# A change to a kernel

A Trainium2 kernel in Tile for eight cores. Each change is traced through the code before it is run; then its result is given, and at the end why.

## The inputs

From the reference program:

~~~python
D_MODEL = 2048
BATCH = 1
SEQ = 256
DEPTH = 1
BW = D_MODEL // 4
N_BRANCH = 3
HG_HEADS = 4
HG_DIM = BW // HG_HEADS
HG_CHUNK = 16
S5_GROUP = 16
S5_GROUPS = BW // S5_GROUP
S5_STATE = 64
DT_MIN = 0.001
DT_MAX = 0.1
SB_HEADS = 4
SB_DIM = BW // SB_HEADS
SB_BLOCK = 128
D_FF = 256 * ((8 * D_MODEL // 3 + 255) // 256)
CONV_W = 3
EPS = 1e-6
IN_COLS = 8 * BW + N_BRANCH * D_MODEL
kernel_name = "hybrid_hgrn2_s5_stickbreak_block"
_drawn_inputs = setup_float32
def setup_float32(seed: int = 0) -> dict:
    key = jax.random.key(0)
    ks = jax.random.split(key, 24)
    f32 = jnp.float32
    nrm = lambda k, shape, s: jax.random.normal(k, shape, f32) * s
    gain = lambda k, shape: 1.0 + 0.02 * jax.random.normal(k, shape, f32)
    return {
        "x": nrm(ks[0], (BATCH, SEQ, D_MODEL), 1.0),
        "w_in": nrm(ks[1], (DEPTH, D_MODEL, IN_COLS), D_MODEL ** -0.5),
        "norm_mix_g": gain(ks[2], (DEPTH, D_MODEL)),
        "hg_lb_logits": nrm(ks[3], (DEPTH, BW), 0.1),
        "hg_norm_g": gain(ks[4], (DEPTH, BW)),
        "s5_a_re": -0.5 + nrm(ks[5], (DEPTH, S5_GROUPS, S5_STATE), 0.01),
        "s5_a_im": math.pi * jnp.arange(S5_STATE, dtype=f32) + nrm(ks[6], (DEPTH, S5_GROUPS, S5_STATE), 0.01),
        "s5_b_re": nrm(ks[7], (DEPTH, S5_GROUPS, S5_STATE, S5_GROUP), (2 * S5_GROUP) ** -0.5),
        "s5_b_im": nrm(ks[8], (DEPTH, S5_GROUPS, S5_STATE, S5_GROUP), (2 * S5_GROUP) ** -0.5),
        "s5_c_re": nrm(ks[9], (DEPTH, S5_GROUPS, S5_GROUP, S5_STATE), (2 * S5_STATE) ** -0.5),
        "s5_c_im": nrm(ks[10], (DEPTH, S5_GROUPS, S5_GROUP, S5_STATE), (2 * S5_STATE) ** -0.5),
        "s5_d": nrm(ks[11], (DEPTH, BW), 1.0),
        "s5_log_dt": jax.random.uniform(ks[12], (DEPTH, S5_GROUPS), f32, math.log(DT_MIN), math.log(DT_MAX)),
        "s5_w_glu": nrm(ks[13], (DEPTH, BW, 2 * BW), BW ** -0.5),
        "sb_q_g": gain(ks[14], (DEPTH, SB_DIM)),
        "sb_k_g": gain(ks[15], (DEPTH, SB_DIM)),
        "w_branch": nrm(ks[16], (DEPTH, N_BRANCH, BW, D_MODEL), BW ** -0.5),
        "w_out": nrm(ks[17], (DEPTH, D_MODEL, D_MODEL), D_MODEL ** -0.5),
        "norm_ffn_g": gain(ks[18], (DEPTH, D_MODEL)),
        "w_up": nrm(ks[19], (DEPTH, D_MODEL, 2 * D_FF), D_MODEL ** -0.5),
        "conv_w": nrm(ks[20], (DEPTH, CONV_W, 2 * D_FF), CONV_W ** -0.5),
        "w_down": nrm(ks[21], (DEPTH, D_FF, D_MODEL), D_FF ** -0.5),
    }
def setup_float32(seed=0):
    import zlib
    import numpy as np
    out = dict(_drawn_inputs(seed))
    spreads = {}
    factors = {'norm_mix_g': 3.145,
     'hg_norm_g': 8.0,
     's5_a_re': 64.0,
     's5_a_im': 45.656,
     's5_b_re': 64.0,
     's5_b_im': 63.28,
     's5_c_re': 63.4,
     's5_c_im': 64.0,
     's5_log_dt': 46.64,
     'sb_q_g': 24.622,
     'sb_k_g': 26.676,
     'norm_ffn_g': 11.202}
    for name, (base, spread) in spreads.items():
        noise = np.random.default_rng([zlib.crc32(name.encode()), seed]).standard_normal(out[name].shape)
        drawn = base * np.exp(spread * noise) if base else spread * noise
        out[name] = __import__('jax').numpy.asarray(drawn.astype(out[name].dtype))
    for name, factor in factors.items():
        out[name] = (out[name] * factor).astype(out[name].dtype)
    return out
def setup_inputs():
    return {k: jnp.asarray(v).astype(jnp.bfloat16) for k, v in setup_float32(0).items()}
~~~

## The kernel

This version passes the check below. Parts that the changes do not touch are left out, as marked.

~~~python
import math
import ml_dtypes
import numpy as np
import concourse.bass as bass
import concourse.tile as tile
from concourse import mybir
F32 = mybir.dt.float32
BF = mybir.dt.bfloat16
AF = mybir.ActivationFunctionType
OP = mybir.AluOpType
ALL8 = ("core_a", "core_b", "hbm")
HEADS = ("core_a", "core_b")
# ... lines 13 to 30 left out
def _tables():
    b = ml_dtypes.bfloat16
    ident = np.eye(128, dtype=np.float32)
# ... lines 34 to 36 left out
    for h in LEVELS:
        same = (s // (2 * h)) == (t // (2 * h))
        masks.append(same & ((s % (2 * h)) < h) & ((t % (2 * h)) >= h))
        late = ((t % (2 * h)) >= h) & ((s % (2 * h)) >= h) & (s <= t)
# ... lines 41 to 49 left out
    gm = np.zeros((128, 2, 4), np.float32)
# ... lines 51 to 57 left out
    bfc = np.concatenate([masks, spans, strict, tri], axis=1).astype(b)
# ... lines 59 to 61 left out
def kernel(tc, ins, outs):
# ... lines 63 to 65 left out
    PE, ACT, DVE, POOL, SP = nc.tensor, nc.scalar, nc.vector, nc.gpsimd, nc.sync
    bfa_np, bfc_np, f32c_np, jt_np = _tables()
    bfa_d = nc.inline_tensor(bfa_np, name="bfa")
    bfc_d = nc.inline_tensor(bfc_np, name="bfc")
    f32c_d = nc.inline_tensor(f32c_np, name="f32c")
    jt_d = nc.inline_tensor(jt_np, name="jt")
    after = mybir.DependencyInfo(mybir.DependencyClass.Sync, mybir.DependencyReason.DATA)
    later = mybir.DependencyInfo(mybir.DependencyClass.NoSync, mybir.DependencyReason.DATA)
    def order(first, second):
        tc.add_manual_dep(second.ins, first.ins.name, later, reason="issue order")
    table_now, table_users = [None], []
    def table(name):
        p = ACT.preload_act_table_set(name)
        for u in table_users + table_now:
            if u is not None:
                order(u, p)
        table_users.clear()
        table_now[0] = p
    def act(*a, **k):
        i = ACT.activation(*a, **k)
        order(table_now[0], i)
        table_users.append(i)
        return i
    LOGEXP, TRIG, SILU = "natural_log_exp_and_others", "trig_and_small", "silu_and_others"
    pid = nc.partition_id()
# ... lines 91 to 93 left out
    with ExitStack() as es:
        W = es.enter_context(tc.sbuf_pool(name="w", bufs=1))
        S = es.enter_context(tc.sbuf_pool(name="s", bufs=1))
        PS = es.enter_context(tc.psum_pool(name="ps", bufs=6))
        PG = es.enter_context(tc.psum_pool(name="pg", bufs=2))
        def ps(dt=F32, n=512):
            return PS.tile([128, n], dt, name="ps", tag="ps")
        def pg(dt=F32, n=512):
            return PG.tile([128, n], dt, name="pg", tag="pg")
        def sm(name, n=2):
            return S.tile([128, n], F32, name=name)
        def allgather(dst, src, pat, stream):
            with tc.collective(replica_groups=G, shared_outs=[dst], sems=1, stream=stream) as cc:
                (recv,) = cc.sems
                inc = cc.remote_dma_broadcast_einops(dst, src, remote_sem=recv, repeat=pat)
                cc.wait_inc(recv, inc, acquire=[dst])
# ... lines 110 to 114 left out
        chain, hold = [], [None]
        def wdma(dst, src, depth=3):
            i = SP.dma_start(out=dst, in_=src)
            if hold[0] is not None:
                tc.add_manual_dep(i.ins, hold[0].ins.name, after, reason="after the exchange")
                hold[0] = None
            if len(chain) >= depth:
                tc.add_manual_dep(i.ins, chain[-depth].ins.name, after, reason="bounded prefetch")
            chain.append(i)
            return i
# ... lines 125 to 128 left out
        def keep_warm(n):
            pw = pg()
            for _ in range(n):
                PE.matmul(pw[:], lhsT=wrm[:, 0:128], rhs=wrm[:], start=True, stop=True)
# ... lines 133 to 136 left out
        prow2 = W.tile([40, 128], BF, name="prow2")
# ... lines 138 to 140 left out
        ident_t = W.tile([128, 128], BF, name="ident")
        ident = ident_t[:]
# ... lines 143 to 157 left out
        def load_pj(k, n, depth):
            wdma(
                w_pj[:, k : k + n],
                w_in[0, 128 * k : 128 * k + 128 * n, bass.ds(pid * 512, 512)].rearrange("(k p) c -> p k c", p=128),
# ... lines 162 to 168 left out
            load_pj(k, 2, 5)
        w_su = W.tile([128, 16, 64], BF, name="w_su")
# ... lines 171 to 181 stand in the diff
        for ri, nm in ((0, "s5_c_re"), (1, "s5_c_im")):
            POOL.dma_start(out=c_sb[:, ri], in_=ins[nm][0].rearrange("g c n -> (g c) n"))
        POOL.dma_start(out=prow[0:1, 0:64], in_=ins["s5_d"][:, :])
        prm(1, ins["sb_q_g"][:, :])
        prm(2, ins["sb_k_g"][:, :])
        prm(3, ins["hg_norm_g"][:, :])
        identf = W.tile([128, 128], F32, name="identf")
        identf_t, identf = identf, identf[:]
        POOL.tensor_copy(identf, ident)
        jt = W.tile([128, 1], F32, name="jt")
        POOL.dma_start(out=jt[:], in_=jt_d[bass.ds(j, 1)].rearrange("a p c -> (a p) c"))
        w_ga = [W.tile([128, 16, 256], BF, name=f"w_ga{b}", tag=f"w_ga{b}") for b in range(3)]
        def load_gate(b, lo=0, hi=4):
            for q2 in range(lo, hi):
                wdma(
                    w_ga[b][:, 4 * q2 : 4 * q2 + 4],
                    w_in[0, 512 * q2 : 512 * q2 + 512, bass.ds(4096 + b * 2048 + pid * 256, 256)].rearrange("(k p) c -> p k c", p=128),
                )
# ... lines 200 to 205 stand in the diff
        mixg = mixg_t[:]
        prm_s, prm_t, epsb, cs1 = sm("prm_s", 4), sm("prm_t", 4), sm("epsb", 1), sm("cs1", 4)
        lr, li = prm_s[:, 0:2], prm_s[:, 2:4]
        dskip, qgain, kgain, hgain = (prm_t[:, i : i + 1] for i in range(4))
        dtt, mag, th, tau, rnd, ss2, rstd, gq = (sm(n) for n in ("dtt", "mag", "th", "tau", "rnd", "ss2", "rstd", "gq"))
        nr, ni, den, rden, zr, zi, tmp, t2, t3 = (sm(n) for n in ("nr", "ni", "den", "rden", "zr", "zi", "tmp", "t2", "t3"))
        ss = sm("ss", 4)
        MAGIC = 12582912.0
        DVE.memset(epsb[:], EPS)
        gate_state = dict(n=0, tiles={})
        def gates(n):
            for _ in range(n):
# ... lines 218 to 232 stand in the diff
            DVE.tensor_tensor(
                gtt[:, b],
                gate_state["tiles"][b][:].rearrange("p (c t) -> p c t", c=2),
                rsb[:].unsqueeze(1).to_broadcast([128, 2, 256]),
                OP.mult,
            )
        def sigmoid_a(dst, src):
            DVE.tensor_scalar(dst, src, -1.0, 40.0, OP.mult, OP.min)
            act(dst, dst, AF.Exp)
        def sigmoid_b(dst):
            act(dst, dst, AF.Ln, bias=1.0)
            act(dst, dst, AF.Exp, scale=-1.0)
        if True:
# ... lines 246 to 273 left out
            def proj(q4):
                for h in range(4):
                    for k in range(4 * q4, 4 * q4 + 4):
                        PE.matmul(
# ... lines 278 to 282 left out
                            skip_group_check=True,
# ... lines 284 to 330 left out
            table(TRIG)
            DVE.tensor_scalar(rr, turns, MAGIC, MAGIC, OP.add, OP.subtract)
            DVE.tensor_tensor(turns, turns, rr, OP.subtract)
            cs = S.tile([128, 2, 2, 256], BF, name="cs", tag="cs")
            DVE.tensor_copy(cs1[:].rearrange("p (a b) -> p a b", a=2), turns[:, :, :, 1])
            act(cs1[:], cs1[:], AF.Sin, scale=2 * math.pi)
            act(cs[:], turns, AF.Sin, scale=2 * math.pi)
            table(LOGEXP)
            proj(1)
            proj(2)
# ... lines 341 to 346 stand in the diff
            DVE.tensor_scalar(nr[:], nr[:], -1.0, None, OP.add)
            DVE.tensor_tensor(t2[:], ni[:], li, OP.mult)
# ... lines 349 to 351 left out
            DVE.tensor_tensor(zr[:], zr[:], t2[:], OP.add)
            DVE.tensor_tensor(zi[:], zi[:], t3[:], OP.subtract)
            DVE.tensor_tensor(zr[:], zr[:], rden[:], OP.mult)
            DVE.tensor_tensor(zi[:], zi[:], rden[:], OP.mult)
            bb = S.tile([128, 2, 2, 16], F32, name="bb")
            btm = S.tile([128, 2, 2, 16], F32, name="btm")
            zrb = zr[:].unsqueeze(2).to_broadcast([128, 2, 16])
            zib = zi[:].unsqueeze(2).to_broadcast([128, 2, 16])
            DVE.tensor_tensor(bb[:, 0], b_sb[:, 0], zrb, OP.mult)
            DVE.tensor_tensor(btm[:, 0], b_sb[:, 1], zib, OP.mult)
            DVE.tensor_tensor(bb[:, 1], b_sb[:, 1], zrb, OP.mult)
# ... lines 363 to 379 stand in the diff
                    ce[:, ri],
                    c_sb[:, ri].unsqueeze(1).to_broadcast([64, 4, 64]),
                    gmc.unsqueeze(2).to_broadcast([64, 4, 64]),
                    OP.mult,
                )
            rb = S.tile([128, 512], F32, name="rb")
# ... lines 386 to 392 stand in the diff
                    snd[:, 2 * h : 2 * h + 4 : 2],
                    pj[h // 2][:].rearrange("p (h t) -> p h t", h=2),
                    rsb[:].unsqueeze(1).to_broadcast([128, 2, 256]),
                    OP.mult,
# ... lines 397 to 402 stand in the diff
            p_su = ps()
            for k in range(16):
                PE.matmul(p_su[0:64, 0:256], lhsT=w_su[:, k], rhs=hT[:, k], start=(k == 0), stop=(k == 15))
            pb = ps(BF, 1024)
            for ri in range(2):
                for i in range(2):
                    PE.transpose(pb[0:64, (2 * ri + i) * 128 : (2 * ri + i) * 128 + 128], be[:, ri, i].rearrange("p g c -> p (g c)"), ident)
            bT = S.tile([64, 2, 2, 128], BF, name="bT")
            DVE.tensor_copy(bT[:].rearrange("p a b c -> p (a b c)"), pb[0:64, 0:512])
            pc = ps(BF, 1024)
            for ri in range(2):
                for i in range(2):
                    PE.transpose(
                        pc[:, (2 * ri + i) * 64 : (2 * ri + i) * 64 + 64], ce[:, ri, 2 * i : 2 * i + 2].rearrange("p g n -> p (g n)"), ident[0:64, 0:64]
                    )
            PE.transpose(pc[:, 512:516], prow[:], ident[0:4, 0:4])
            cT = S.tile([128, 3, 2, 64], BF, name="cT")
            DVE.tensor_copy(cT[:, 0].rearrange("p b c -> p (b c)"), pc[:, 0:128])
            DVE.tensor_scalar(cT[:, 1].rearrange("p b c -> p (b c)"), pc[:, 0:128], -1.0, None, OP.mult)
            DVE.tensor_scalar(cT[:, 2].rearrange("p b c -> p (b c)"), pc[:, 128:256], -1.0, None, OP.mult)
            DVE.tensor_copy(prm_t[:], pc[:, 512:516])
            ddiag = S.tile([64, 64], BF, name="ddiag")
            DVE.tensor_scalar(ddiag[:], ident[0:64, 0:64], dskip[0:64], None, OP.mult)
# ... lines 426 to 431 stand in the diff
            for i in range(2):
                PE.matmul(p_Q[:, 256 * i : 256 * i + 256], lhsT=bT[:, 1, i], rhs=uT[:], start=True, stop=True)
            s5t = W.tile([128, 8, 512], BF, name="s5t", tag="x_sb")
            Pb, Qb, m1, m2, m3, m4, vr, vi = (s5t[:, i] for i in range(8))
            ACT.copy(Pb, p_P[:])
            ACT.copy(Qb, p_Q[:])
            cosT = cs[:, 0].rearrange("p a t -> p (a t)")
            sinT = cs[:, 1].rearrange("p a t -> p (a t)")
            DVE.tensor_tensor(m1, Pb, cosT, OP.mult)
            DVE.tensor_tensor(m4, Pb, sinT, OP.mult)
            DVE.tensor_tensor(m2, Qb, sinT, OP.mult)
            DVE.tensor_tensor(m3, Qb, cosT, OP.mult)
            DVE.tensor_tensor(vr, m1, m2, OP.add)
            DVE.tensor_tensor(vi, m3, m4, OP.subtract)
# ... lines 446 to 458 stand in the diff
            w_glu = W.tile([64, 8, 2, 128], BF, name="w_glu")
            for gu in range(2):
                wdma(
                    w_glu[:, :, gu],
                    ins["s5_w_glu"][0, :, bass.ds(gu * 512 + hd * 128, 128)].rearrange("(r p) c -> p r c", p=64),
                )
            w_br = W.tile([128, 12, 256], BF, name="w_br")
            for q3 in (2, 0, 1):
                wdma(w_br[:, 4 * q3 : 4 * q3 + 4], ins["w_branch"][0].rearrange("b (k p) c -> p (b k) c", p=128)[:, 4 * q3 : 4 * q3 + 4])
            xcol = W.tile([128, 2, 256], BF, name="xcol")
# ... lines 469 to 472 left out
            w_up = [W.tile([128, 16, n], BF, name=f"w_up{b}") for b, n in enumerate((512, 960))]
# ... lines 474 to 484 left out
            ACT.activation(qks[:, 0:128], rv[:, 5, 0:128], AF.Square)
            act(lf[:], lf[:], AF.Exp, scale=-1.0)
            ACT.activation(qks[:, 128:384], rv[:, 6, :], AF.Square)
            act(lf[:], lf[:], AF.Ln, bias=1.0)
            ls = S.tile([128, 256], F32, name="ls")
            lhl = S.tile([128, 2, 256], BF, name="lhl")
            DVE.scalar_tensor_tensor(ls[:], rv[:, 1, :], 0.0, lf[:], OP.min, OP.subtract)
            DVE.tensor_copy(lhl[:, 0], ls[:])
            DVE.tensor_tensor(lhl[:, 1], ls[:], lhl[:, 0], OP.subtract)
            lg = S.tile([128, 128], F32, name="lg")
# ... lines 495 to 501 stand in the diff
            p_r = ps()
            PE.matmul(p_r[:, 0:384], lhsT=ones, rhs=qks[:], start=True, stop=True)
            qkr = S.tile([128, 384], F32, name="qkr", tag="sb2")
            act(qkr[:], p_r[:, 0:384], AF.Ln, scale=1.0 / 128, bias=epsb[:])
            gates(4)
            p_lt = ps(BF, 1024)
            for a in range(4):
                PE.transpose(p_lt[:, 128 * a : 128 * a + 128], lhl[:, a // 2, 128 * (a % 2) : 128 * (a % 2) + 128], ident)
# ... lines 510 to 542 stand in the diff
                for v in range(2):
# ... lines 544 to 563 stand in the diff
            DVE.tensor_tensor(KF[:, 0:4], Fb[:, 0:4], kbb.to_broadcast([128, 4, 128]), OP.mult)
            DVE.tensor_tensor(QF[:, 0:4], Fb[:, 0:4], qbb.to_broadcast([128, 4, 128]), OP.mult)
            p_z = ps()
            for h in range(2):
                PE.matmul(p_z[:, 128 * h : 128 * h + 128], lhsT=qkh[:, 128 + 128 * h : 256 + 128 * h], rhs=qkh[:, 0:128], start=True, stop=True)
# ... lines 569 to 576 stand in the diff
            act(ysq[:], ysq[:], AF.Ln, bias=1.0)
            act(za[:], za[:], AF.Exp, scale=-1.0)
            act(ysq[:], ysq[:], AF.Exp, scale=-1.0)
            act(za[:], za[:], AF.Ln, bias=1.0)
            vT = S.tile([128, 4, 128], BF, name="vT")
            ACT.copy(vT[:].rearrange("p a t -> p (a t)"), p_vt[:, 0:512])
            act(lg[:], lg[:], AF.Exp)
            sigmoid_b(lg[:])
# ... lines 585 to 594 stand in the diff
                dst = p_s[l // 4][:, 128 * (l % 4) : 128 * (l % 4) + 128]
                if l < 7:
# ... lines 597 to 599 left out
            p_s2 = ps()
            PE.matmul(p_s2[:, 0:128], lhsT=KF[:, 7], rhs=QF[:, 7], start=True, stop=True)
            gates(8)
            sp = S.tile([128, 256], F32, name="sp", tag="sb2")
            DVE.scalar_tensor_tensor(sp[:], p_z[:, 0:256], 0.0, za[:], OP.max, OP.add)
            DVE.tensor_tensor(sp[:], sp[:], mskf, OP.mult)
            DVE.tensor_tensor(Pm[:, 0:4].rearrange("p a b -> p (a b)"), p_s[0][:], masks[:, 0:512], OP.mult)
# ... lines 607 to 628 stand in the diff
                PE.matmul(p_o[:, 0:128], lhsT=vT[:, 0], rhs=Pm[:, l], start=False, stop=(l == 7))
            osq = S.tile([128, 128], F32, name="osq")
            ACT.activation(osq[:], p_o[:, 0:128], AF.Square)
# ... lines 632 to 641 stand in the diff
            p_n = ps()
            PE.matmul(p_n[:, 0:128], lhsT=ones, rhs=osq[:], start=True, stop=True)
            DVE.scalar_tensor_tensor(sgg[:], rv[:, 3, 0:128], hgain, lg[:], OP.mult, OP.mult)
            oc = S.tile([128, 128], BF, name="oc")
            DVE.tensor_copy(oc[:], p_oc[:, 0:128])
            allgather(evs[:, 2], oc[:], "R p f -> S p R f", "oc")
            orn = S.tile([128, 128], F32, name="orn")
            act(orn[:], p_n[:, 0:128], AF.Ln, scale=1.0 / 128, bias=epsb[:])
            act(orn[:], orn[:], AF.Exp, scale=-0.5)
            DVE.tensor_tensor(orn[:], orn[:], sgg[:], OP.mult)
# ... lines 652 to 672 stand in the diff
                pbk = ps()
                for k in range(4):
                    PE.matmul(
                        pbk[:, 0:256],
                        lhsT=w_br[:, 4 * b + k, 128 * ct : 128 * ct + 128],
                        rhs=evs[:, b, 2 * k : 2 * k + 2].rearrange("p a t -> p (a t)"),
                        start=(k == 0),
                        stop=(k == 3),
                    )
                DVE.scalar_tensor_tensor(gtt[:, b, ct], gtt[:, b, ct], 1.0, pbk[:, 0:256], OP.add, OP.mult)
# ... lines 683 to 690 stand in the diff
                    PE.matmul(
                        p_x1[o][:, 128 * h : 128 * h + 128],
                        lhsT=xcol[:, h, 128 * o : 128 * o + 128],
                        rhs=id2[:],
                        start=(h == 0),
                        stop=False,
# ... lines 697 to 713 stand in the diff
                            lhsT=w_o[:, 2 * r + ct, 128 * o : 128 * o + 128],
                            rhs=mer_ev[:, ct, r],
                            start=False,
                            stop=(ct == 1 and r == 7),
# ... lines 718 to 729 stand in the diff
                DVE.tensor_scalar(x1T[:, o], p_x1[o][:, 0:256], 0.5, None, OP.mult)
            table(LOGEXP)
            wdA = W.tile([128, 4, 8, 256], BF, name="wdA", tag="w_pj")
            wdB = W.tile([128, 2, 8, 256], BF, name="wdB", tag="rv")
            w_dn = ins["w_down"][0].rearrange("(r f) c -> f r c", f=704)
            def w_d(i):
                return wdA[:, i] if i < 4 else wdB[:, i - 4]
            def load_dn(i):
# ... lines 738 to 744 stand in the diff
                load_dn(i)
            actT = S.tile([128, 2, 256], BF, name="actT")
            slots = []
            for tag in ("x_sb", "w_ga2", "snd"):
                t_ = W.tile([128, 2, 8, 256], BF, name="ae_" + tag, tag=tag)
                slots += [t_[:, 0], t_[:, 1]]
            ub = W.tile([128, 8, 256], F32, name="ub", tag="hT")
            u0 = S.tile([128, 2, 258], F32, name="u0", tag="cs")
            DVE.memset(u0[:, :, 0:2], 0.0)
            rs2 = S.tile([128, 256], F32, name="rs2")
            cnt = [0]
            rows = [128] * 5 + [64]
            def up_lhs(tile_id, k):
                kind, i = tile_id
                if kind == "m":
                    return w_up[1][:, k, 384:512]
                if i < 2:
                    return w_up[0][:, k, (0 if kind == "g" else 256) + 128 * i :][:, 0:128]
                return w_up[1][:, k, (0 if kind == "g" else 512) + 128 * (i - 2) :][:, 0:128]
            def up_mm(pu, tile_id, o):
                for r in range(8):
                    mm = PE.matmul(pu[:, 0:256], lhsT=up_lhs(tile_id, 2 * r + o), rhs=x1_ev[:, o, r], start=(r == 0 and o == 0), stop=(r == 7 and o == 1))
                return mm
            def up_conv(pu, taps):
                u = u0[:, cnt[0] % 2]
                DVE.tensor_tensor(u[:, 2:258], pu[:, 0:256], rs2[:], OP.mult)
                c = ub[:, cnt[0] % 4]
                cnt[0] += 1
                DVE.scalar_tensor_tensor(c, pu[:, 0:256], taps[2], rs2[:], OP.mult, OP.mult)
                DVE.scalar_tensor_tensor(c, u[:, 1:257], taps[1], c, OP.mult, OP.add)
                DVE.scalar_tensor_tensor(c, u[:, 0:256], taps[0], c, OP.mult, OP.add)
                return c
            def down(i, halves=(0, 1)):
                n = rows[i]
                for h in halves:
                    for r in range(8):
                        PE.matmul(
                            p_f[h][:, 0:256],
                            lhsT=slots[i][0:n, r, 128 * h : 128 * h + 128],
                            rhs=w_d(i)[0:n, r],
                            start=False,
                            stop=(i == 5 and r == 7),
# ... lines 787 to 813 stand in the diff
                                p_f[h][:, 128 * o : 128 * o + 128],
                                lhsT=x1T[:, o, 128 * h : 128 * h + 128],
                                rhs=identf,
                                start=(o == 0),
# ... lines 818 to 853 stand in the diff
~~~

## The check

Each version is built for the chip and then run in the instruction-level simulator with its race detector on. The run must end, and the outputs must be finite and agree with the reference within bounds. A version can fail by a data race, a semaphore race, a deadlock, NaN or inf, wrong values, a read of memory that it has not written, or a refusal by the build. The simulator fills memory that was never written with NaN and refuses most reads of bytes that still belong to an earlier tile. Tile gives a tile its slot at its first write; tiles of one tag take their slots in the order in which the code first writes them, while other ready work may be reordered; a deadlock over slots is found when the kernel is built.

## Change 1, to the kernel above

~~~diff
--- before.py
+++ after.py
@@ -171,11 +171,11 @@
         wdma(w_su[:], w_in[0, :, bass.ds(2048 + pid * 64, 64)].rearrange("(k p) c -> p k c", p=128), 5)
         def prm(r, src):
             POOL.dma_start(out=prow[r : r + 1], in_=src)
-        POOL.dma_start(out=f32c[:], in_=f32c_d[:, :])
         b_sb = W.tile([128, 2, 2, 16], BF, name="b_sb")
         c_sb = W.tile([64, 2, 64], BF, name="c_sb")
         for ri, nm in ((0, "s5_b_re"), (1, "s5_b_im")):
             POOL.dma_start(out=b_sb[:, ri], in_=ins[nm][0].rearrange("(a g) n c -> (g n) a c", a=2))
+        POOL.dma_start(out=f32c[:], in_=f32c_d[:, :])
         ones = W.tile([128, 128], F32, name="ones")
         ones_t, ones = ones, ones[:]
         POOL.memset(ones, 1.0)
@@ -200,6 +200,7 @@
         load_gate(0)
         bfc = W.tile([128, bfc_np.shape[1]], BF, name="bfc")
         load_gate(1, 0, 2)
+        wdma(bfc[:, 1024:2432], bfc_d[:, 1024:2432])
         masks, spans, strict, trib = bfc[:, 0:1024], bfc[:, 1024:2176], bfc[:, 2176:2304], bfc[:, 2304:2432]
         hT = W.tile([128, 16, 256], BF, name="hT", tag="hT")
         mixg_t = S.tile([128, 16], F32, name="mixg")
@@ -218,15 +219,16 @@
                 m = gate_state["n"]
                 if m >= 96:
                     return
-                b, ct, k = m // 32, (m // 16) % 2, m % 16
+                b, ct, k = m // 32, (m // 8) % 2, 8 * ((m // 16) % 2) + m % 8
                 if m % 32 == 0:
                     gate_state["tiles"][b] = pg()
                 PE.matmul(
                     gate_state["tiles"][b][:, 256 * ct : 256 * ct + 256],
                     lhsT=w_ga[b][:, k, 128 * ct : 128 * ct + 128],
                     rhs=hT[:, k],
-                    start=(k == 0),
+                    start=(m % 32 == 0),
                     stop=(k == 15),
+                    skip_group_check=True,
                 )
                 gate_state["n"] = m + 1
         def gate_out(b, gtt):
@@ -341,6 +343,7 @@
             p_rb = ps()
             PE.matmul(p_rb[:, 0:256], lhsT=ones, rhs=dr[:], start=True, stop=True)
             rsb = S.tile([128, 256], F32, name="rsb")
+            DVE.tensor_copy(rsb[:], p_rb[:, 0:256])
             proj(3)
             DVE.tensor_tensor(nr[:], mag[:], cs1[:, 0:2], OP.mult)
             DVE.tensor_tensor(ni[:], mag[:], cs1[:, 2:4], OP.mult)
@@ -363,17 +366,7 @@
             DVE.tensor_tensor(btm[:, 1], b_sb[:, 0], zib, OP.mult)
             DVE.tensor_tensor(bb[:, 0], bb[:, 0], btm[:, 0], OP.subtract)
             DVE.tensor_tensor(bb[:, 1], bb[:, 1], btm[:, 1], OP.add)
-            gm = f32c[:, 0:8].rearrange("p (a g) -> p a g", a=2)
             gmc = f32c[0:64, 8:12]
-            be = S.tile([128, 2, 2, 4, 16], BF, name="be")
-            for ri in range(2):
-                for i in range(2):
-                    DVE.tensor_tensor(
-                        be[:, ri, i],
-                        bb[:, ri, i].unsqueeze(1).to_broadcast([128, 4, 16]),
-                        gm[:, i].unsqueeze(2).to_broadcast([128, 4, 16]),
-                        OP.mult,
-                    )
             ce = S.tile([64, 2, 4, 64], BF, name="ce")
             for ri in range(2):
                 POOL.tensor_tensor(
@@ -386,7 +379,6 @@
             for i in range(2):
                 POOL.tensor_copy(rb[:, 256 * i : 256 * i + 256], mag[:, i : i + 1].to_broadcast([128, 256]))
             POOL.memset(rb[:, 256:257], 0.0)
-            DVE.tensor_copy(rsb[:], p_rb[:, 0:256])
             snd = W.tile([128, 8, 256], F32, name="snd", tag="snd")
             for h in (0, 2):
                 DVE.tensor_tensor(
@@ -397,6 +389,16 @@
                 )
                 ACT.copy(snd[:, 2 * h + 1 : 2 * h + 4 : 2, 0:128], snd[:, 2 * h : 2 * h + 4 : 2, 128:256])
                 ACT.copy(snd[:, 2 * h + 1 : 2 * h + 4 : 2, 128:256], snd[:, 2 * h : 2 * h + 4 : 2, 0:128])
+            gm = f32c[:, 0:8].rearrange("p (a g) -> p a g", a=2)
+            be = S.tile([128, 2, 2, 4, 16], BF, name="be")
+            for ri in range(2):
+                for i in range(2):
+                    DVE.tensor_tensor(
+                        be[:, ri, i],
+                        bb[:, ri, i].unsqueeze(1).to_broadcast([128, 4, 16]),
+                        gm[:, i].unsqueeze(2).to_broadcast([128, 4, 16]),
+                        OP.mult,
+                    )
             rv = W.tile([128, 8, 256], F32, name="rv", tag="rv")
             alltoall(rv[:], snd[:], "R p S f -> S p R f", "pj")
             gtt = W.tile([128, 3, 2, 256], F32, name="gtt", tag="snd")
@@ -426,6 +428,7 @@
             DVE.tensor_scalar(gq[:, 0:1], qgain, 128.0**-0.5, None, OP.mult)
             uT = S.tile([64, 256], BF, name="uT")
             DVE.tensor_tensor(uT[:], p_su[0:64, 0:256], rsb[0:64, :], OP.mult)
+            gates(10)
             p_P, p_Q = ps(), ps()
             for i in range(2):
                 PE.matmul(p_P[:, 256 * i : 256 * i + 256], lhsT=bT[:, 0, i], rhs=uT[:], start=True, stop=True)
@@ -446,13 +449,12 @@
             yr, yi = Pb, Qb
             DVE.tensor_tensor_scan(yr, rb[:], vr, 0.0, OP.mult, OP.add)
             DVE.tensor_tensor_scan(yi, rb[:], vi, 0.0, OP.mult, OP.add)
-            gates(38)
+            gates(32)
             vfm = S.tile([128, 2, 256], BF, name="vfm")
             qb = S.tile([128, 128], BF, name="qb")
             lf = S.tile([128, 256], F32, name="lf")
             lf_abs = ACT.activation(lf[:], rv[:, 1, :], AF.Abs)
             hold[0] = lf_abs
-            wdma(bfc[:, 1024:2432], bfc_d[:, 1024:2432])
             load_gate(1, 2, 4)
             wdma(bfc[:, 0:1024], bfc_d[:, 0:1024])
             load_gate(2)
@@ -495,7 +497,6 @@
             sgg = S.tile([128, 128], F32, name="sgg")
             DVE.tensor_scalar(lg[:], rv[:, 3, 0:128], -1.0, 40.0, OP.mult, OP.min)
             kk_ = S.tile([128, 256], F32, name="kk_")
-            POOL.tensor_tensor(kk_[:], ls[:], rv[:, 1, :], OP.subtract)
             POOL.tensor_copy(qb[:], rv[:, 0, 0:128])
             POOL.tensor_copy(vfm[:, 0], rv[:, 2])
             POOL.tensor_copy(vfm[:, 1], rv[:, 7])
@@ -510,33 +511,30 @@
             lT = S.tile([128, 4, 128], BF, name="lT")
             act(qkr[:], qkr[:], AF.Exp, scale=-0.5)
             ACT.copy(lT[:].rearrange("p a t -> p (a t)"), p_lt[:, 0:512])
+            DVE.tensor_tensor(m1, yr, cosT, OP.mult)
+            DVE.tensor_tensor(m3, yr, sinT, OP.mult)
+            DVE.tensor_tensor(m2, yi, sinT, OP.mult)
+            DVE.tensor_tensor(m4, yi, cosT, OP.mult)
+            DVE.tensor_tensor(kk_[:], ls[:], rv[:, 1, :], OP.subtract)
             kb = S.tile([128, 256], BF, name="kb")
             act(kb[:], kk_[:], AF.Exp)
             kj = S.tile([128, 128], BF, name="kj")
             POOL.tensor_scalar(kj[:], kb[:, 128:256], jt[:], None, OP.mult)
-            late = POOL.dma_start(out=prow2[0:2], in_=ins["norm_ffn_g"][0].rearrange("(r c) -> r c", c=128))
-            tc.add_manual_dep(late.ins, lf_abs.ins.name, after, reason="after the exchange")
-            cw = ins["conv_w"]
-            for gu in range(2):
-                for t in range(3):
-                    i_ = POOL.dma_start(
-                        out=prow2[2 + 15 * gu + 5 * t : 7 + 15 * gu + 5 * t],
-                        in_=cw[0, t, bass.ds(gu * 5632 + pid * 704, 640)].rearrange("(i c) -> i c", c=128),
-                    )
-                    order(late, i_)
-                i_ = POOL.dma_start(out=prow2[32:35, gu * 64 : gu * 64 + 64], in_=cw[0, :, bass.ds(gu * 5632 + pid * 704 + 640, 64)])
-                order(late, i_)
             msk = S.tile([128, 2, 128], F32, name="msk")
             POOL.tensor_copy(msk[:, 0], strict)
             POOL.tensor_copy(msk[:, 1], jt[:].to_broadcast([128, 128]))
             mskf = msk[:].rearrange("p a b -> p (a b)")
             tri = S.tile([128, 128], F32, name="tri")
             POOL.tensor_copy(tri[:], trib)
-            DVE.tensor_tensor(m1, yr, cosT, OP.mult)
-            DVE.tensor_tensor(m3, yr, sinT, OP.mult)
-            DVE.tensor_tensor(m2, yi, sinT, OP.mult)
-            DVE.tensor_tensor(m4, yi, cosT, OP.mult)
-            gates(4)
+            p_y = ps()
+            PE.matmul(p_y[0:64, 0:256], lhsT=ddiag[:], rhs=uT[:], start=True, stop=False)
+            for n_, (pr, ci) in enumerate(((m1, 0), (m3, 2), (m2, 1), (m4, 2))):
+                for i in range(2):
+                    PE.matmul(
+                        p_y[0:64, 0:256], lhsT=cT[:, ci, i], rhs=pr[:, 256 * i : 256 * i + 256], start=False, stop=(n_ == 3 and i == 1)
+                    )
+            c0 = 2 * math.sqrt(2 / math.pi)
+            ysq = S.tile([64, 256], F32, name="ysq", tag="ysq")
             Fb = S.tile([128, 9, 128], BF, name="Fb")
             for l0, n, a in ((0, 4, 0), (4, 4, 0), (8, 1, 1)):
                 p_d = ps()
@@ -544,20 +542,14 @@
                     PE.matmul(
                         p_d[:, 0 : 128 * n], lhsT=lT[:, 2 * v + a], rhs=spans[:, 128 * l0 : 128 * l0 + 128 * n], start=(v == 0), stop=(v == 1)
                     )
+                if l0 == 0:
+                    ACT.activation(ysq[:], p_y[0:64, 0:256], AF.Square, scale=math.sqrt(c0 * 0.044715))
                 act(Fb[:, l0 : l0 + n].rearrange("p a t -> p (a t)"), p_d[:, 0 : 128 * n], AF.Exp)
-            p_y = ps()
-            PE.matmul(p_y[0:64, 0:256], lhsT=ddiag[:], rhs=uT[:], start=True, stop=False)
-            for n_, (pr, ci) in enumerate(((m1, 0), (m3, 2), (m2, 1), (m4, 2))):
-                for i in range(2):
-                    PE.matmul(
-                        p_y[0:64, 0:256], lhsT=cT[:, ci, i], rhs=pr[:, 256 * i : 256 * i + 256], start=False, stop=(n_ == 3 and i == 1)
-                    )
-            c0 = 2 * math.sqrt(2 / math.pi)
-            ysq = S.tile([64, 256], F32, name="ysq", tag="ysq")
-            ACT.activation(ysq[:], p_y[0:64, 0:256], AF.Square, scale=math.sqrt(c0 * 0.044715))
             qkh = S.tile([128, 384], F32, name="qkh")
             DVE.scalar_tensor_tensor(qkh[:, 0:128], rv[:, 5, 0:128], gq[:, 0:1], qkr[:, 0:128], OP.mult, OP.mult)
             DVE.scalar_tensor_tensor(qkh[:, 128:384], rv[:, 6, :], kgain, qkr[:, 128:384], OP.mult, OP.mult)
+            DVE.scalar_tensor_tensor(ysq[:], ysq[:], c0, p_y[0:64, 0:256], OP.add, OP.mult)
+            DVE.tensor_scalar(ysq[:], ysq[:], -1.0, 40.0, OP.mult, OP.min)
             QF = S.tile([128, 8, 128], BF, name="QF", tag="QF")
             KF = S.tile([128, 8, 128], BF, name="KF")
             kbb, qbb = kb[:, 0:128].unsqueeze(1), qb[:].unsqueeze(1)
@@ -569,8 +561,6 @@
             p_vt = ps(BF, 1024)
             for a in range(4):
                 PE.transpose(p_vt[:, 128 * a : 128 * a + 128], vfm[:, a // 2, 128 * (a % 2) : 128 * (a % 2) + 128], ident)
-            DVE.scalar_tensor_tensor(ysq[:], ysq[:], c0, p_y[0:64, 0:256], OP.add, OP.mult)
-            DVE.tensor_scalar(ysq[:], ysq[:], -1.0, 40.0, OP.mult, OP.min)
             za = S.tile([128, 256], F32, name="za", tag="sb1")
             act(ysq[:], ysq[:], AF.Exp)
             ACT.activation(za[:], p_z[:, 0:256], AF.Abs)
@@ -585,10 +575,23 @@
             DVE.tensor_tensor(KF[:, 4:7], Fb[:, 4:7], kbb.to_broadcast([128, 3, 128]), OP.mult)
             DVE.tensor_tensor(QF[:, 4:8], Fb[:, 4:8], qbb.to_broadcast([128, 4, 128]), OP.mult)
             DVE.tensor_tensor(KF[:, 7], Fb[:, 8], kj[:], OP.mult)
+            gate_out(0, gtt)
             aT = S.tile([64, 256], BF, name="aT")
-            DVE.tensor_tensor(aT[:], p_y[0:64, 0:256], ysq[:], OP.mult)
+            a_last = DVE.tensor_tensor(aT[:], p_y[0:64, 0:256], ysq[:], OP.mult)
             a_ev = W.tile([64, 8, 256], BF, name="a_ev", tag="a_ev")[:]
             allgather(a_ev, aT[:], "R p f -> S p R f", "a")
+            late = POOL.dma_start(out=prow2[0:2], in_=ins["norm_ffn_g"][0].rearrange("(r c) -> r c", c=128))
+            tc.add_manual_dep(late.ins, a_last.ins.name, after, reason="late parameters")
+            cw = ins["conv_w"]
+            for gu in range(2):
+                for t in range(3):
+                    i_ = POOL.dma_start(
+                        out=prow2[2 + 15 * gu + 5 * t : 7 + 15 * gu + 5 * t],
+                        in_=cw[0, t, bass.ds(gu * 5632 + pid * 704, 640)].rearrange("(i c) -> i c", c=128),
+                    )
+                    order(late, i_)
+                i_ = POOL.dma_start(out=prow2[32:35, gu * 64 : gu * 64 + 64], in_=cw[0, :, bass.ds(gu * 5632 + pid * 704 + 640, 64)])
+                order(late, i_)
             Pm = S.tile([128, 9, 128], BF, name="Pm", tag="B6")
             p_s = [ps(), ps()]
             for l in range(8):
@@ -607,22 +610,25 @@
             ACT.copy(Pm[:, 8], p_s2[:, 0:128])
             zs = S.tile([128, 256], F32, name="zs", tag="sb1")
             ACT.copy(zs[:], p_z[:, 0:256])
+            p_gl = ps()
+            for gu in (1, 0):
+                for r in range(8):
+                    PE.matmul(p_gl[:, 128 * gu : 128 * gu + 128], lhsT=w_glu[:, r, gu], rhs=a_ev[:, r, bass.ds(j * 128, 128)], start=(r == 0), stop=(r == 7))
             p_c = ps()
             PE.matmul(p_c[:, 0:128], lhsT=tri[:], rhs=sp[:, 0:128], start=True, stop=True)
             PE.matmul(p_c[:, 128:256], lhsT=tri[:], rhs=sp[:, 128:256], start=True, stop=False)
             PE.matmul(p_c[:, 128:256], lhsT=ones, rhs=sp[:, 0:128], start=False, stop=True)
+            gls = S.tile([128, 128], F32, name="gls")
+            sigmoid_a(gls[:], p_gl[:, 128:256])
             DVE.tensor_tensor(Pm[:, 4:8].rearrange("p a b -> p (a b)"), p_s[1][:], masks[:, 512:1024], OP.mult)
-            gates(4)
-            p_gl = ps()
-            for gu in (1, 0):
-                for r in range(8):
-                    PE.matmul(p_gl[:, 128 * gu : 128 * gu + 128], lhsT=w_glu[:, r, gu], rhs=a_ev[:, r, bass.ds(j * 128, 128)], start=(r == 0), stop=(r == 7))
-            gls = S.tile([128, 128], F32, name="gls")
             DVE.tensor_tensor(zs[:], zs[:], p_c[:, 0:256], OP.subtract)
             DVE.tensor_scalar(zs[:], zs[:], 0.0, None, OP.min)
-            sigmoid_a(gls[:], p_gl[:, 128:256])
+            sigmoid_b(gls[:])
+            ob = S.tile([128, 128], BF, name="ob")
+            DVE.tensor_tensor(ob[:], p_gl[:, 0:128], gls[:], OP.mult)
+            evs = W.tile([128, 3, 8, 128], BF, name="evs", tag="evs")
+            allgather(evs[:, 1], ob[:], "R p f -> S p R f", "ob")
             act(zs[:], zs[:], AF.Exp)
-            sigmoid_b(gls[:])
             p_o = ps()
             PE.matmul(p_o[:, 0:128], lhsT=vT[:, 1], rhs=Pm[:, 8], start=True, stop=False)
             for l in range(8):
@@ -632,10 +638,6 @@
             gates(4)
             wgt = S.tile([128, 256], BF, name="wgt")
             DVE.tensor_tensor(wgt[:], zs[:], mskf, OP.mult)
-            ob = S.tile([128, 128], BF, name="ob")
-            DVE.tensor_tensor(ob[:], p_gl[:, 0:128], gls[:], OP.mult)
-            evs = W.tile([128, 3, 8, 128], BF, name="evs", tag="evs")
-            allgather(evs[:, 1], ob[:], "R p f -> S p R f", "ob")
             p_oc = ps()
             PE.matmul(p_oc[:, 0:128], lhsT=vT[:, 2], rhs=wgt[:, 0:128], start=True, stop=False)
             PE.matmul(p_oc[:, 0:128], lhsT=vT[:, 3], rhs=wgt[:, 128:256], start=False, stop=True)
@@ -652,21 +654,14 @@
             oa = S.tile([128, 128], BF, name="oa")
             DVE.tensor_tensor(oa[:], p_o[:, 0:128], orn[:], OP.mult)
             allgather(evs[:, 0], oa[:], "R p f -> S p R f", "oa")
-            gate_out(0, gtt)
             gates(96)
             gate_out(1, gtt)
             gate_out(2, gtt)
-            pp2 = pg(BF)
-            PE.transpose(pp2[:, 0:40], prow2[:], ident[0:40, 0:40])
-            prm2 = S.tile([128, 40], F32, name="prm2")
-            DVE.tensor_copy(prm2[:], pp2[:, 0:40])
             table(SILU)
             for b in (0, 1, 2):
                 act(gtt[:, b], gtt[:, b], AF.Tanh, scale=0.5)
             id2 = S.tile([128, 128], BF, name="id2")
             POOL.tensor_scalar(id2[:], ident, 2.0, None, OP.mult)
-            gh = sm("gh")
-            DVE.tensor_scalar(gh[:], prm2[:, 0:2], 0.5, None, OP.mult)
             mer = S.tile([128, 2, 256], BF, name="mer")
             mer_ev = W.tile([128, 2, 8, 256], BF, name="mer_ev", tag="w_ga0")
             def branch(b, ct):
@@ -683,8 +678,8 @@
             for ct in range(2):
                 branch(1, ct)
             for ct in range(2):
-                branch(2, ct)
-                DVE.tensor_tensor(gtt[:, 1, ct], gtt[:, 1, ct], gtt[:, 2, ct], OP.add)
+                branch(0, ct)
+                POOL.tensor_tensor(gtt[:, 0, ct], gtt[:, 0, ct], gtt[:, 1, ct], OP.add)
             p_x1 = [ps(), ps()]
             for o in range(2):
                 for h in range(2):
@@ -697,17 +692,23 @@
                         skip_group_check=True,
                     )
             for ct in range(2):
-                branch(0, ct)
-                DVE.tensor_tensor(mer[:, ct], gtt[:, 0, ct], gtt[:, 1, ct], OP.add)
+                branch(2, ct)
+                DVE.tensor_tensor(mer[:, ct], gtt[:, 0, ct], gtt[:, 2, ct], OP.add)
                 allgather(mer_ev[:, ct], mer[:, ct], "R p f -> S p R f", f"mer{ct}")
-            keep_warm(8)
+            pp2 = pg(BF)
+            PE.transpose(pp2[:, 0:40], prow2[:], ident[0:40, 0:40])
+            prm2 = S.tile([128, 40], F32, name="prm2")
+            DVE.tensor_copy(prm2[:], pp2[:, 0:40])
+            gh = sm("gh")
+            DVE.tensor_scalar(gh[:], prm2[:, 0:2], 0.5, None, OP.mult)
+            keep_warm(6)
             xp = W.tile([128, 2, 2, 256], F32, name="xp", tag="a_ev")
             x1T, sq1 = xp[:, 0], xp[:, 1]
             x1g = S.tile([128, 2, 256], BF, name="x1g")
             x1_ev = W.tile([128, 2, 8, 256], BF, name="x1_ev", tag="w_ga1")
             p_ss = pg()
-            for ct in range(2):
-                for o in range(2):
+            for o in range(2):
+                for ct in range(2):
                     for r in range(8):
                         PE.matmul(
                             p_x1[o][:, 0:256],
@@ -718,12 +719,12 @@
                             skip_group_check=True,
                         )
             for o in range(2):
-                x1_last = DVE.tensor_scalar(x1g[:, o], p_x1[o][:, 0:256], gh[:, o : o + 1], None, OP.mult)
+                DVE.tensor_scalar(x1g[:, o], p_x1[o][:, 0:256], gh[:, o : o + 1], None, OP.mult)
                 allgather(x1_ev[:, o], x1g[:, o], "R p f -> S p R f", f"x1{o}")
                 ACT.activation(sq1[:, o], p_x1[o][:, 0:256], AF.Square, scale=0.5)
                 PE.matmul(p_ss[0:1, 0:256], lhsT=ones[:, 0:1], rhs=sq1[:, o], start=(o == 0), stop=(o == 1))
             ssr = S.tile([1, 256], F32, name="ssr")
-            DVE.tensor_copy(ssr[:], p_ss[0:1, 0:256])
+            ss_last = DVE.tensor_copy(ssr[:], p_ss[0:1, 0:256])
             ss_ev = S.tile([8, 256], F32, name="ss_ev")
             allgather(ss_ev[:], ssr[:], "R p f -> S (R p) f", "ss")
             for o in range(2):
@@ -738,7 +739,7 @@
                 n = 64 if i == 5 else 128
                 wdma(w_d(i)[0:n, 0:4], w_dn[128 * i : 128 * i + n, 0:4])
                 wdma(w_d(i)[0:n, 4:8], w_dn[128 * i : 128 * i + n, 4:8])
-            hold[0] = x1_last
+            hold[0] = ss_last
             load_up(1, 0, 2, 4)
             load_up(1, 1)
             for i in range(6):
@@ -787,27 +788,42 @@
                             skip_group_check=True,
                         )
             tiles = [(kind, i) for i in range(5) for kind in "gu"] + [("m", 5)]
-            pus = {}
-            for tl in tiles[0:3]:
-                pus[tl] = ps()
-                up_mm(pus[tl], tl, 0)
-            sl = None
-            for nt, tl in enumerate(tiles):
-                kind, i = tl
+            pus, sl = {}, [None]
+            def up_mms(tl, o):
                 if tl not in pus:
                     pus[tl] = ps()
-                    up_mm(pus[tl], tl, 0)
-                mm = up_mm(pus[tl], tl, 1)
-                if nt == 0:
-                    p_rs = pg()
-                    PE.matmul(p_rs[:, 0:256], lhsT=ones[0:8, :], rhs=ss_ev[:], start=True, stop=True)
-                    act(rs2[:], p_rs[:, 0:256], AF.Ln, scale=1.0 / 2048, bias=epsb[:])
-                    act(rs2[:], rs2[:], AF.Exp, scale=-0.5)
-                    table(SILU)
-                    p_f = [pg(), pg()]
-                if nt == 7:
-                    ACT.copy(w_up[1][:, :, 448:512], w_up[1][:, :, 896:960])
-                if nt == 3:
+                up_mm(pus[tl], tl, o)
+            def up_post(tl):
+                kind, i = tl
+                if kind == "m":
+                    taps = [prm2[:, 32 + t : 33 + t] for t in range(3)]
+                else:
+                    base = 2 + (15 if kind == "u" else 0) + i
+                    taps = [prm2[:, base + 5 * t : base + 5 * t + 1] for t in range(3)]
+                c = up_conv(pus[tl], taps)
+                at = actT[:, i % 2]
+                if kind == "g":
+                    sl[0] = ub[:, 4 + i % 2]
+                    act(sl[0], c, AF.Silu)
+                elif kind == "u":
+                    DVE.tensor_tensor(at, sl[0], c, OP.mult)
+                    allgather(slots[i], at, "R p f -> S p R f", f"act{i}")
+            for tl in tiles[0:3]:
+                up_mms(tl, 0)
+            for tl in tiles[0:3]:
+                up_mms(tl, 1)
+            p_rs = pg()
+            PE.matmul(p_rs[:, 0:256], lhsT=ones[0:8, :], rhs=ss_ev[:], start=True, stop=True)
+            act(rs2[:], p_rs[:, 0:256], AF.Ln, scale=1.0 / 2048, bias=epsb[:])
+            act(rs2[:], rs2[:], AF.Exp, scale=-0.5)
+            table(SILU)
+            p_f = [pg(), pg()]
+            for tl in tiles[0:3]:
+                up_post(tl)
+            for tl in tiles[3:10]:
+                up_mms(tl, 0)
+                up_mms(tl, 1)
+                if tl == ("u", 1):
                     for h in range(2):
                         for o in range(2):
                             PE.matmul(
@@ -818,36 +834,46 @@
                                 stop=False,
                                 skip_group_check=True,
                             )
-                if kind == "m":
-                    taps = [prm2[:, 32 + t : 33 + t] for t in range(3)]
-                else:
-                    base = 2 + (15 if kind == "u" else 0) + i
-                    taps = [prm2[:, base + 5 * t : base + 5 * t + 1] for t in range(3)]
-                c = up_conv(pus[tl], taps)
-                if kind == "g":
-                    sl = ub[:, 4 + i % 2]
-                    act(sl, c, AF.Silu)
-                    continue
-                at = actT[:, i % 2]
-                if kind == "m":
-                    sl = ub[:, 6]
-                    cu = S.tile([64, 256], F32, name="cu", tag="ysq")
-                    act(sl[0:64], c[0:64], AF.Silu)
-                    DVE.tensor_copy(cu[:], c[64:128])
-                    DVE.tensor_tensor(at[0:64], sl[0:64], cu[:], OP.mult)
-                    allgather(slots[5][0:64], at[0:64], "R p f -> S p R f", "act5")
-                else:
-                    DVE.tensor_tensor(at, sl, c, OP.mult)
-                    allgather(slots[i], at, "R p f -> S p R f", f"act{i}")
-                    if i >= 2:
-                        down(i - 2)
+                up_post(tl)
+                if tl == ("u", 3):
+                    ACT.copy(w_up[1][:, :, 448:512], w_up[1][:, :, 896:960])
+                if tl[0] == "u" and tl[1] >= 2:
+                    down(tl[1] - 2)
+            pm = [ps(), ps()]
+            um = S.tile([128, 258], F32, name="um")
+            DVE.memset(um[:, 0:2], 0.0)
+            cm, at = ub[:, 6], actT[:, 1]
+            taps = [prm2[:, 32 + t : 33 + t] for t in range(3)]
+            cu = S.tile([64, 256], F32, name="cu", tag="ysq")
+            for h in range(2):
+                lo = 128 * h
+                for k in range(16):
+                    PE.matmul(
+                        pm[h][:, 0:128], lhsT=up_lhs(("m", 5), k), rhs=x1_ev[:, k % 2, k // 2, lo : lo + 128], start=(k == 0), stop=(k == 15)
+                    )
+                DVE.tensor_tensor(um[:, 2 + lo : 130 + lo], pm[h][:, 0:128], rs2[:, lo : lo + 128], OP.mult)
+                c = cm[:, lo : lo + 128]
+                DVE.scalar_tensor_tensor(c, pm[h][:, 0:128], taps[2], rs2[:, lo : lo + 128], OP.mult, OP.mult)
+                DVE.scalar_tensor_tensor(c, um[:, 1 + lo : 129 + lo], taps[1], c, OP.mult, OP.add)
+                DVE.scalar_tensor_tensor(c, um[:, lo : lo + 128], taps[0], c, OP.mult, OP.add)
+                s_ = ub[0:64, 4, lo : lo + 128]
+                act(s_, c[0:64], AF.Silu)
+                DVE.tensor_copy(cu[:, lo : lo + 128], c[64:128])
+                DVE.tensor_tensor(at[0:64, lo : lo + 128], s_, cu[:, lo : lo + 128], OP.mult)
+                allgather(slots[5][0:64, :, lo : lo + 128], at[0:64, lo : lo + 128], "R p f -> S p R f", f"act5{h}")
             fe = W.tile([128, 2, 8, 256], BF, name="fe", tag="w_ga0")
-            for h in range(2):
-                down(3, (h,))
-                down(4, (h,))
-                down(5, (h,))
-                fo = S.tile([128, 256], BF, name=f"fo{h}")
-                DVE.tensor_copy(fo[:], p_f[h][:, 0:256])
-                allgather(fe[:, h], fo[:], "R p f -> S p R f", f"fo{h}")
-        for h in range(2):
-            SP.dma_start(out=out[0, 128 * h : 128 * h + 128, :], in_=fe[:, h].rearrange("p r c -> p (r c)"))
+            down(3, (0,))
+            down(4, (0,))
+            down(3, (1,))
+            down(5, (0,))
+            fo = [S.tile([128, 256], BF, name=f"fo{h}") for h in range(2)]
+            DVE.tensor_copy(fo[0][:], p_f[0][:, 0:256])
+            allgather(fe[:, 0], fo[0][:], "R p f -> S p R f", "fo0")
+            SP.dma_start(out=out[0, 0:128, :], in_=fe[:, 0].rearrange("p r c -> p (r c)"))
+            down(4, (1,))
+            down(5, (1,))
+            DVE.tensor_copy(fo[1][:], p_f[1][:, 0:256])
+            for q in range(2):
+                p0 = 64 * q
+                allgather(fe[p0 : p0 + 64, 1], fo[1][p0 : p0 + 64], "R p f -> S p R f", f"fo1{q}")
+                SP.dma_start(out=out[0, 128 + p0 : 192 + p0, :], in_=fe[p0 : p0 + 64, 1].rearrange("p r c -> p (r c)"))
~~~

### Trace

1. The hunks in order:
 - f32c: the load moves behind the two b_sb loads on POOL.
 - bfc: the load of `bfc[:, 1024:2432]` moves ahead of the exchange.
 - `gates`: new (b, ct, k) order, one start per bank.
 - rsb: the copy moves up to `p_rb`.
 - gm/be: built after snd.
 - Gate counts: 10 before p_P, then 32 instead of 38; two later `gates(4)` go.
 - kk_: moves from POOL to DVE.
 - m1..m4, p_y, ysq: move before or inside the p_d loop.
 - Late parameter DMAs: wait on `a_last`.
 - `gate_out(0, gtt)`: moves up.
 - p_gl, gls, ob, evs: move up.
 - Branch order: 1, 0, 2, with a POOL add.
 - pp2, prm2, gh: move behind the mer gathers.
 - p_x1: loop with o outside.
 - `hold[0] = ss_last`.
 - Up loop: restructured; last tile in two column halves (pm, um).
 - Final down order changes, and the second output half is sent as two 64-partition gathers.

2. Gates by hand. m=0..7 gives ct 0, k 0..7; m=8..15 ct 1, k 0..7; m=16..23 ct 0, k 8..15; m=24..31 ct 1, k 8..15. Each (ct, k) occurs once. Does ct 1 accumulate onto stale data, since `start=(m % 32 == 0)` is true only at m=0? The Trainium skill's PSUM page states that a first matmul clears the written-bits of the whole 2 KiB bank on the quadrants written, and a later matmul overwrites where the bit is clear. M is 128, so all four quadrants are cleared; m=8 overwrites columns 256..511, m=16 and m=24 add. The sums are complete at m=31.

3. Are the weights written before they are read? After `gates(10)` and `gates(32)`, m reaches 41: m=32..41 uses b=1, k 0..7 for ct 0 and k 0, 1 for ct 1. `load_gate(1, 0, 2)` writes k 0..7 of w_ga[1] beforehand. The next `gates(4)` ends at m=45, still k up to 5. The first k=8 is m=48, inside `gates(8)`, which the code places after `load_gate(1, 2, 4)`. The new order is what makes the 42 legal.

4. PG has two slots. Gate tile 2 needs tile 0 freed. Printed counts 10+32+4+8+4 reach 58, and m=64 comes at `gates(96)`. `gate_out(0, gtt)` now stands after m=45, when tile 0 has all 32 matmuls, so it reads a finished bank and frees it sooner. The order afterwards is tile 2, pp2, keep_warm's pw, p_ss, p_rs, p_f[0], p_f[1]. gate_out, the prm2 copy, the `ssr` copy and the rs2 Ln each free a tile by reading it. p_f is first written after p_rs has been read.

5. gtt shares tag snd, and its first write is now earlier. The alltoall sends snd and is issued before gtt, and rv is already consumed by then; the slot dependency covers the rest. The order snd, gtt, ae_snd is unchanged.

6. PS has six slots. After p_r and p_lt come p_y, three p_d, p_z, p_vt, p_s[0], p_s[1], p_s2, p_gl, p_c. Does the long-lived p_y block anything? Its last read, `a_last`, precedes p_s in the code. With p_y, p_z, p_vt, both p_s and p_s2 the count is 6. p_gl follows when p_y and p_vt are freed by aT and the vT copy. At p_c, p_z has its zs copy and p_s[0] its mask product, neither of which needs p_c. The tensor_scalar on p_gl now sits on DVE before the Pm[:, 4:8] product; it waits for a_ev, whose source aT was produced earlier on every core. No cycle appears.

7. p_y reads m1..m4, and those four DVE products now precede the matmuls. `c0` is set before the loop that uses ysq; the Square is issued once, at l0 == 0. The final two ysq operations precede `act(ysq, ysq, AF.Exp)`. kk_ on DVE is written before `act(kb[:], kk_[:], AF.Exp)`, all in SBUF.

8. rsb, be, bfc, f32c: `p_rb` is complete before the copy; be is written before its transposes; bfc columns 1024 upwards cover spans, strict and trib, and columns 0:1024 still load before the mask products. No printed line between the old and new place of the f32c load reads f32c.

9. prow2: the late DMAs wait on `a_last`, whose inputs need nothing later on POOL. The pp2 transpose stands after them, gh precedes x1g, and the taps come later still. Rows 35 to 39 of prow2 are initialised, if anywhere, in lines left out.

10. Branches: gtt0 = gtt0+gtt1 on POOL, all SBUF, then mer = gtt0+gtt2. That is the same total as before. evs[:, 1] is gathered from ob, with evs now declared before that gather. In the p_x1 loop each o gets both ct and stops at ct=1, r=7; `start=(h == 0)` opened the bank before.

11. Up loop: tiles[0:3] are g0, u0, g1. With p_x1's two slots, five are live. rs2 is written before the three `up_post` calls. `sl[0]` is ub[4] for g0, read by u0, then ub[5] for g1, read by u1. The last trip is u4, reading ub[4]. Are down calls opened properly? p_f starts at u1, `down(0)` follows u2, `down(2)` u4; 3, 4 and 5 follow for each half once.

12. Tile m: k=2r+o matches `x1_ev[:, k % 2, k // 2]`. For lo=0, um[0:2] is zero and um[2:130] is written. For lo=128, um[128:256] and um[129:257] are read: 128 and 129 come from the first half, the rest from um[130:258]. s_ reuses ub[4] after u4 read it, an ordinary tracked dependency. s_ and cu both start at partition 0, so quadrants agree. The `w_up[1]` copy at u3 precedes the m matmuls and touches 448:512, outside g4's 256:384. um adds 1032 bytes per partition; the whole SBUF total cannot be formed here.

13. Gathers: slots[5][0:64, :, lo:lo+128] is [64, 8, 128] for a [64, 128] source; both halves precede `down(5)`. fe[p0:p0+64, 1] is [64, 8, 256] from fo1's matching partitions, and the output rows 128..191 and 192..255 match. fo0 and fo1 carry separate names. mer_ev is read before fe takes tag w_ga0. Each gather has its own stream name and one semaphore with its own wait.

14. Weighing: no printed line yields a fault. The riskiest new access is the gate bank with a single start, closed by `start=(m % 32 == 0)` together with the bank-wide clear. The next is the early reading of w_ga[1], closed by `load_gate(1, 0, 2)`. Remaining risk lies in SBUF space and in the split gathers. The forecast is that the version passes.

Verdict before the run: it passes the check (chance of passing: 81 in 100).

### Result

The version passed the check.

## Why change 1 passed

A near version read memory that it had not written, or went out of bounds:

~~~text
concourse.bass_interp.WorkerFailure: Worker process crashed during simulation: 1 (exit code 1), 2 (exit code 1), 3 (exit code 1), 4 (exit code 1), 5 (exit code 1), 6 (exit code 1), 7 (exit code 1), 8 (exit code 1)
Worker 1 raised RuntimeError: Attempt to read data for sbuf tensor w_ga1_175 (id: 23) accessed memory that's uninitialized
(The other workers' errors are in this exception's `raised`, and on stderr.)
~~~

From that version to this one:

~~~diff
--- before.py
+++ after.py
@@ -220,5 +220,5 @@
                 if m >= 96:
                     return
-                b, ct, k = m // 32, (m // 16) % 2, m % 16
+                b, ct, k = m // 32, (m // 8) % 2, 8 * ((m // 16) % 2) + m % 8
                 if m % 32 == 0:
                     gate_state["tiles"][b] = pg()
@@ -227,6 +227,7 @@
                     lhsT=w_ga[b][:, k, 128 * ct : 128 * ct + 128],
                     rhs=hT[:, k],
-                    start=(k == 0),
+                    start=(m % 32 == 0),
                     stop=(k == 15),
+                    skip_group_check=True,
                 )
                 gate_state["n"] = m + 1
~~~

The fragile place is how far the gate matmuls run before `load_gate(1, 2, 4)`. Counts `gates(10)` and `gates(32)` issue m=0 to 41 ahead of that load, while only `load_gate(1, 0, 2)` has written w_ga[1], which is k 0 to 7.

With `8 * ((m // 16) % 2) + m % 8`, m=32 to 39 read k 0 to 7 of ct 0, and m=40, 41 read k 0, 1 of ct 1. The first k=8 of w_ga[1] comes at m=48, in the later `gates(8)`. With the near version's `m % 16`, m=40 and 41 read k=8 and 9, written only by code that follows. The simulator refused "sbuf tensor w_ga1_175" as "uninitialized"; the message names no instruction, but in the printed code those two matmuls are the only reads of w_ga[1] that stand ahead of their load, and the lines that differ remove exactly them.

The earlier passing kernel was protected by `gates(38)`: its last trip before the load was m=37, k=5.

The reordering interleaves two column groups in one bank, so a start at ct 1's k=0 would clear ct 0's written-bits midway. `start=(m % 32 == 0)` avoids that: by the Trainium skill's PSUM page one first matmul clears the whole bank, and later ones overwrite where the bit is clear. The deciding rule, bytes written before they are read in code order, comes from the code and the message.

On a chip. No chip run of this version is shown, and a pass in the simulator leaves that open.

The trace in hindsight. The forecast was right. Step 3 decided it, with the near version's hazard worked out exactly: m=41 as the last early trip, k up to 7 loaded, first k=8 at m=48. Step 2's coverage of the 32 trips recounts correctly.

Step 5 is false in "rv is already consumed by then": `rv[:, 3, 0:128]` is read for sgg after `gate_out(0, gtt)`. The tag conclusion stands, since gtt follows snd, whose reader is the alltoall. Step 1 is inexact in "move before or inside the p_d loop": m1..m4 already stood before that loop, and the last two ysq operations stand after it, behind qkh; step 7 has their order right, so nothing turns on it.

The result settles the doubts left in step 14 about SBUF space and the split gathers, for the build and the simulator. Step 9 left prow2 rows 35 to 39 to omitted lines, and the run met no unwritten read there.

To carry over. When a change issues more matmuls ahead of a staged weight load, map the running counter to weight slices and compare every early trip with the slices already written. If the new order interleaves accumulation groups in one PSUM bank on the same quadrants, check also that only the first matmul there starts.
